# A change to a kernel

A Trainium2 kernel in raw Bass. Each change is traced through the code before it is run; then its result is given, and at the end why.

## The inputs

From the reference program:

~~~python
D_MODEL = 1024
BATCH = 1
SEQ = 512
DEPTH = 2
N_MEM = 256
N_MIXERS = 2
N_A = (DEPTH + 1) // 2
N_B = DEPTH // 2
MIX_WIDTH = D_MODEL
MEM_HEADS = 4
MEM_HEAD_DIM = MIX_WIDTH // 4 // MEM_HEADS
MEM_WIDTH = MEM_HEADS * MEM_HEAD_DIM
MIXER_WIDTH = MIX_WIDTH - MEM_WIDTH
GLA_HEADS = 4
GLA_DV = MIXER_WIDTH // GLA_HEADS
GLA_DK = GLA_DV // 2
GLA_HK = GLA_HEADS * GLA_DK
GLA_GATE_RANK = 16
GLA_GATE_TAU = 16.0
GLA_CHUNK = 64
GLA_IN = 2 * GLA_HK + MIXER_WIDTH + GLA_GATE_RANK + MEM_WIDTH + MIX_WIDTH
DIL_GROUPS = ((128, 1), (512, 4), (2048, 16))
DIL_HEADS = 6
DIL_HEAD_DIM = MIXER_WIDTH // DIL_HEADS
DIL_IN = len(DIL_GROUPS) * 3 * MIXER_WIDTH + MEM_WIDTH + MIX_WIDTH
ROPE_THETA = 500000.0
ROPE_DIM = DIL_HEAD_DIM // 4
NORM_EPS = 1e-6
CTX_LEN = 256
GRID_W = 64
HG_WIDTH = D_MODEL // 2
HG_DIM = 128
HG_HEADS = HG_WIDTH // HG_DIM
CHUNK = 64
DA_WIDTH = D_MODEL // 4
DA_HEADS = 4
DA_V = DA_WIDTH // DA_HEADS
DA_QK = DA_V // 2
Q_BLOCK = 128
FT_GROUPS = 4
def setup_inputs(seed=0):
    out = dict(first_inputs(seed))
    for name, value in second_inputs(seed + 1).items():
        if name != "x":
            out[name + "_2"] = value
    return out
def setup_inputs(seed=0):
    import zlib
    import numpy as np
    out = dict(_drawn_inputs(seed))
    spreads = {}
    factors = {'mem_norm_w': 8.0,
     'norm_w': 2.813,
     'b_gate': 2.694,
     'gla_norm_w': 5.505,
     'norm_g_2': 3.02,
     'hg_lb_logits_2': 8.0,
     'hg_onorm_2': 8.0,
     'da_subln_2': 8.0}
    for name, (base, spread) in spreads.items():
        noise = np.random.default_rng([zlib.crc32(name.encode()), seed]).standard_normal(out[name].shape)
        drawn = base * np.exp(spread * noise) if base else spread * noise
        out[name] = __import__('jax').numpy.asarray(drawn.astype(out[name].dtype))
    for name, factor in factors.items():
        out[name] = (out[name] * factor).astype(out[name].dtype)
    return out
~~~

## The kernel

This version passes the check below. Parts that the changes do not touch are left out, as marked.

~~~python
# ... lines 1 to 4 stand in the diff
import concourse.bass as bass
from concourse import mybir
F32 = mybir.dt.float32
F32R = mybir.dt.float32r
BF16 = mybir.dt.bfloat16
U16 = mybir.dt.uint16
ALU = mybir.AluOpType
ACT = mybir.ActivationFunctionType
AX = mybir.AxisListType.X
# ... lines 14 to 38 left out
        lo, hi = CW[name]
# ... lines 40 to 90 left out
        self.steps, self.count = [], Counter()
    def add(self, kind, *key):
        self.count[kind] += 1
        self.steps.append((kind, self.count[kind], key))
        return self.count[kind]
class Ring:
    def __init__(self, *aps):
        self.aps, self.until, self.busy, self.i = list(aps), [() for _ in aps], [False] * len(aps), 0
    def full(self):
        return all(self.busy)
    def take(self):
        assert not self.full()
        while self.busy[self.i % len(self.aps)]:
            self.i += 1
        j = self.i % len(self.aps)
        self.i += 1
        self.busy[j] = True
        return j, self.aps[j], self.until[j]
    def done(self, j, *points):
        self.until[j], self.busy[j] = points, False
# ... lines 111 to 113 left out
    def wait_ge(self, name, value):
        if self.met.get(name, 0) < value:
            self.met[name] = value
            self.o.wait_ge(self.sems(name), value)
    def wait_all(self, points):
        for name, value in points:
            self.wait_ge(name, value)
# ... lines 121 to 124 left out
    def activation(self, out, in_, func, **kw):
        need = ACT_SET.get(func)
        if need is not None and need != self.loaded:
            self.o.preload_act_table_set(need)
            self.loaded = need
        return self.o.activation(out, in_, func, **kw)
def interleave(jobs, width):
    live, jobs = [], list(jobs)
    while live or jobs:
        while jobs and len(live) < width:
            live.append(jobs.pop(0))
        for j in list(live):
            if next(j, "end") == "end":
                live.remove(j)
def together(lead, follow, rate, start=0):
    for _ in range(start):
        next(follow, None)
    due = 0
    for _ in lead:
        due += rate
        while due >= 1:
            due -= 1
            next(follow, None)
    for _ in follow:
        pass
class Chunk:
    def __init__(self, slot, view, ready, until, loads):
        self.slot, self.view, self.ready, self.until, self.loads = slot, view, ready, until, loads
class Proj:
    def __init__(self, out, pairs, need, until, copies, free):
        self.out, self.pairs, self.need, self.until, self.copies, self.free = out, pairs, need, until, copies, free
        self.n, self.done = 0, []
# ... lines 157 to 162 left out
        self.K, self.V, self.nt, self.q, self.dirs, self.v, self.outs, self.b = K, V, nt, q, dirs, v, outs, bufs
        self.pair, self.turn, self.prod, self.out, self.need, self.vneed = pair, turn, prod, out, need, vneed
        self.state, self.q_ready, self.steps, self.lv, self.am, self.slots = {}, {}, [], {}, {}, {}
        self.gate = None
        self.cum, self.kt, self.dec = {}, {}, {}
def build(nc, A, out, dump=None):
    with ExitStack() as ctx:
        made = {}
        def sem(name):
            if name not in made:
                made[name] = ctx.enter_context(nc.semaphore("s_" + name))
            return made[name]
        PS = ctx.enter_context(nc.psum_tensor("PS", [128, 8, 512], F32))[:, :, :]
        top = [-(-nc.sbuf_base // 32) * 32]
        def at(name, offset, cols, dt=F32):
# ... lines 178 to 185 left out
        MISC = sb("MISC", 128)
        STAT = sb("STAT", 64 * 8)
        X = sb("X", 4096)
        XC = sb("XC", 2048)
        HT = sb("HT", 8 * 768)
        WR = sb("WR", 2 * 4096)
        HNB = sb("HNB", 1024)
        EX = sb("EX", 4096)
        AR_AT = top[0]
        ARN = (nc.sbuf_usable_end - AR_AT) // 4
        AR = at("AR", AR_AT, ARN)
        XSP = nc.dram_tensor("x_spill", (128, 6144), F32, kind="Internal").ap()
        class Arena:
            def __init__(self, base=AR, size=ARN, at=0):
                self.at, self.base, self.size = at, base, size
            def get(self, cols):
                assert self.at + cols <= self.size, (self.at, cols, self.size)
                self.at += cols
                return self.base[:, self.at - cols:self.at]
# ... lines 205 to 212 left out
        MX = EX[:, 0:2048].rearrange("p (i n) -> p i n", i=2)
        hk = lambda k: HT3[:, k, :]
        xt = lambda i: X3[:, i, :] if i < 4 else XC3[:, i - 4, :]
        NBG, GNW, SUBC, LB = MISC[0:96, 0:4], MISC[:, 4:7], MISC[:, 7:9], MISC[:, 9:11]
# ... lines 217 to 228 left out
        def stat(base, size, n):
            j = 8 * (base + (n - 1) % size)
            return STAT[:, j:j + 8]
        bank = lambda b: PS[:, b, :]
        def banks(*ids):
            return Ring(*[bank(b) for b in ids])
        def pair(b):
            return PS[:, b:b + 2, :]
        P = Plan()
# ... lines 238 to 260 left out
        def proj(out_, pairs, chunk, need, until, copies, free=()):
# ... lines 262 to 278 left out
        def tok(act_k, i, chunk, c0, n, ring, need, dst, eng, scale=None, free=(), K=8):
# ... lines 280 to 284 left out
        def feat(act_k, lo, hi, chunk, c0, m, ring, need, dst, eng, scale=None, free=(), K=8):
# ... lines 286 to 317 left out
        ar = Arena()
# ... lines 319 to 321 left out
        ar = Arena()
# ... lines 323 to 326 left out
        th = norms([Norm(MX[:, i, :], [HT3], 128 * i, vec("mem_norm"), None, [("mem", 16)]) for i in range(2)])
# ... lines 328 to 383 left out
        def project_out(BRv, nb, tiles, gain, extra, wout, copy_to, need=None, after=None, taken=()):
# ... lines 385 to 422 left out
        def modulation(l, halves, mbank, tbank, halves_until=(), m_until=(), t_until=()):
            hring, mb, tb = Ring(*halves), Ring(bank(mbank)), Ring(bank(tbank))
            hring.until, mb.until, tb.until = [halves_until, halves_until], [m_until], [t_until]
            for c in range(12):
                w = load(A["w_mod_2"][l][:, 512 * c:512 * c + 512], 8, 512)
                jh, half, h_until = hring.take()
                j, m, until = mb.take()
                for p in proj(m[0:2, :], [(CV[:, k, :], w.view[:, k, :]) for k in range(8)], w, [], until,
                              [("d", half, m[0:2, :], None)], h_until):
                    yield
                mb.done(j, *p.done)
                yield
                j, t, until = tb.take()
# ... lines 436 to 441 stand in the diff
        qkf = ar.get(8 * 512).rearrange("p (f n) -> p f n", f=8)
        VG = ar.get(4 * 768).rearrange("p (i n) -> p i n", i=4)
        LGA = ar.get(4 * 512).rearrange("p (f n) -> p f n", f=4)
        at0 = ar.at
        GL = ar.get(512)
        WGU = ar.get(384)
# ... lines 448 to 460 stand in the diff
                jk, kh, kh_until = b["KH"].take()
                jt, kt, kt_until = b["KT"][d].take()
                js, sp, sp_until = b["SP"][d].take()
                jq, qh, qh_until = b["QH"][d].take()
                jd, dec, dec_until = b["DEC"][d].take()
                H.kt[d], H.dec[d] = kt, dec
                H.state[d] = dict(sp=sp[0:K, 0:nt * V].rearrange("p (i n) -> p i n", n=V), until=sp_until, at={})
                H.slots[d] = (jt, js, jq, jd)
                n = P.add("hp1", H, d, kh[0:K, 0:H.nt * 128], kh_until, dec, dec_until, qh[0:K, 0:nt * 128], qh_until)
                H.cum[d] = ("hp_c", n)
                yield
                n = P.add("hp2", H, d, kh[0:K, 0:128 * nt], qh[0:K, 0:128 * nt])
                H.q_ready[d] = (qh, ("hp_p", n))
                yield
                got = []
                for a in range(0, nt, 4):
                    e = min(nt, a + 4)
                    j, bk, until = H.turn.take()
                    m = P.add("hp3", H, d, a, e, kh, kt, bk, until, kt_until, ("hp_m", n))
                    H.turn.done(j, ("hp_v", m))
                    got.append(("hp_v", m))
                    yield
# ... lines 483 to 489 stand in the diff
                some = H.steps[g0:g0 + per]
                j, bk, until = H.turn.take()
                n = P.add("hp4", H, some, bk, until)
                yield
                for s_, (a, d) in enumerate(some):
                    order = H.dirs[d][3]
                    m = P.add("hp5", H, a, d, bk[0:K, V * s_:V * s_ + V], n)
                    H.state[d]["at"][order[a + 1]] = ("hp_u", m)
                    H.state[d]["last"] = ("hp_u", m)
# ... lines 499 to 506 stand in the diff
            for d in range(len(H.dirs)):
                j, xb, until = H.b["X"][d].take()
                n = P.add("hl1", H, i, d, xb, until)
                H.lv[i][d] = dict(j=j, xb=xb, exped=("hl_e", n))
        def levels_weigh(H, at_):
            i = H.outs[at_]
            for d in range(len(H.dirs)):
                n = P.add("hl2", H, i, d, H.lv[i][d])
                H.lv[i][d]["weighed"] = [("hl_p", n), ("hl_q", n)]
        def levels_multiply(H, i):
            for d in range(len(H.dirs)):
                L = H.lv[i][d]
# ... lines 519 to 522 left out
        def levels_reduce(H, i):
            H.am[i] = []
            for d in range(len(H.dirs)):
                if d:
                    yield
                L = H.lv[i][d]
                jm, M, m_until = H.b["M"].take()
# ... lines 530 to 540 left out
        def output_end(H, i, n, j, bk):
            m = P.add("hoe", H, i, bk, n)
# ... lines 543 to 548 stand in the diff
                if at_ + 1 < len(H.outs):
                    levels_begin(H, at_ + 1)
                yield
                late = i
# ... lines 553 to 558 left out
            n, j, bk = output(H, late)
            output_end(H, late, n, j, bk)
# ... lines 561 to 567 stand in the diff
        th = norms([Norm(X3[:, i, :], [HT3], 128 * i, vec("norm"), None, [("x", 16)]) for i in range(4)])
        r = banks(0, 1, 2, 3, 4, 5, 6, 7)
# ... lines 570 to 593 left out
        for h, H in enumerate(glas):
# ... lines 595 to 615 left out
        ar = Arena(at=first_base)
# ... lines 617 to 624 left out
        th = norms([Norm(X3[:, i, :], [HT3], 128 * i, vec("norm", 8), None, []) for i in range(4)])
# ... lines 626 to 632 left out
        tring = banks(5, 6)
        oring.until[0], tring.until[1] = r.until[1], r.until[0]
        SG, RT, SB, PTb = Ring(*SGs), Ring(*RTs), Ring(*SBs), Ring(*PTbs)
        sall, sall_until = PS[:, 0:3, :], [(("norm_m", 2 * P.count["norm2"]),)]
        lring.until[0] = sall_until[0]
# ... lines 638 to 667 left out
                    def late(sg=sg, jg=jg, n=n, s_=s_, i=i):
                        j, tb, until = tring.take()
                        eng = eng_of(i)
                        turn_counts["q" + eng] += 1
                        m = P.add("qturn", [sg[:, 128 * gg:128 * gg + 128] for gg in range(3)], tb, until, ("rope_d", n),
                                  QK[:, 3 * s_:3 * s_ + 3, 128 * i:128 * i + 128], eng, free)
                        SG.done(jg, ("qturn_p", m))
                        tring.done(j, ("qturn_" + eng, turn_counts["q" + eng]))
                        done.append(tring.until[j][0])
                    yield
            qk_done[h] = done
        class Att:
            pass
        def head_attend(h):
            QK, V_ = qkT[h % 2], VV[h % 2]
            for i in range(4):
# ... lines 684 to 715 left out
                j, ob, until = oring.take()
# ... lines 717 to 752 left out
        def scale_cols(ar, l, j, gc):
            cols = [ar.get(8) for _ in range(2)]
            for who in range(2):
                n = P.add("cols", cols[who], modcol(l, j, who), gc)
            return cols, ("cols", n)
        def add_normed(y, i, GV, need):
# ... lines 759 to 809 stand in the diff
            w2 = A["w_in_2"][l]
            gc = lambda j: gcol(l, j)
            ar = Arena()
            BR = ar.get(6 * 768).rearrange("p (i n) -> p i n", i=6)
            FTT = ar.get(2 * 768).rearrange("p (f n) -> p f n", f=2)
            base = ar.at
            cols, cneed = scale_cols(ar, l, 1, gc(0))
            th = norms([Norm(xt(i), [HT3], 128 * i, cols[i // 4], modcol(l, 0, i // 4), [cneed, *xneed]) for i in range(6)])
# ... lines 818 to 825 stand in the diff
                lring.until[b_] = (("norm_m", 2 * P.count["norm2"]),)
            w = load(w2[:, 2560:3072], 8, 512)
            for i in range(6):
# ... lines 829 to 836 left out
                j, tb, until = tring.take()
# ... lines 838 to 849 left out
            for who, (n, name, tiles0, off) in enumerate(((T, "k_dft", 0, 0), (TC, "k_dftc", 4, 512))):
# ... lines 851 to 863 left out
                for f in range(2):
                    j, bk, until = tring.take()
                    p = proj_now(bk[:, 0:n], [(cs64[:, 128 * c:128 * c + 128], PQ[:, c, f, 0:n]) for c in range(2)], None, ready, until,
                                 [(eng_of(f), FTT[:, f, off:off + n], bk[:, 0:n], None)])
# ... lines 868 to 875 stand in the diff
                    if b_:
                        return X[:, 768 * n:768 * n + 768] if n < 5 else XC[:, 768 * (n - 5):768 * (n - 4)]
# ... lines 878 to 898 stand in the diff
                w = load([(0, 128, w2[:, 128 * h:128 * h + 128]), (128, 128, w2[:, 1536 + 128 * h:1536 + 128 * h + 128]),
                          (256, 128, w2[:, 2048 + 128 * h:2048 + 128 * h + 128])], 8, 384)
# ... lines 901 to 923 left out
                w = load([(0, 128, w2[:, 512 + 128 * h:512 + 128 * h + 128]), (128, 128, w2[:, 1024 + 128 * h:1024 + 128 * h + 128])], 8, 256)
                yield
# ... lines 926 to 976 stand in the diff
            GV, gneed = residual_rows(ar, l, 2, gc(1))
            ON = vec("hg_onorm", l, 1)
# ... lines 979 to 990 left out
            TT = 128 * nt
# ... lines 992 to 995 left out
            HH = [k3(HR[:, 8 * TT * p_:8 * TT * (p_ + 1)], 8) for p_ in range(2)]
            xar = Arena(EX, 4096)
            cols, cneed = scale_cols(xar, l, 4, gc(2))
            tmps = [xar.get(512) for _ in range(2)]
            th = norms([Norm(xt(i), HH, 128 * i, cols[i // 4], modcol(l, 3, i // 4), [cneed]) for i in range(nt)], tmps)
# ... lines 1001 to 1098 left out
        def pe_program(e):
            mm = lambda o, l, r, start, stop: e.o.matmul(o, l, r, start=start, stop=stop, skip_group_check=True)
            def turn(bk, ins):
                for i, a in enumerate(ins):
                    m = e.o.transpose(bk[0:a.shape[1], 128 * i:128 * i + a.shape[0]], a, ident[0:a.shape[0], 0:a.shape[0]])
                return m
            def group(o, pairs):
                for i, (l, r) in enumerate(pairs):
                    m = mm(o, l, r, i == 0, i == len(pairs) - 1)
                return m
# ... lines 1109 to 1112 left out
                e.o.drain().then_inc(sem("fence"))
# ... lines 1114 to 1170 left out
            def hl3(n, H, i, d, L, until):
                k = H.dirs[d][0]
                x3 = L["xb"][0:H.K, :].rearrange("p (l n) -> p l n", l=7)
                sv = L["S"].rearrange("p b n -> p (b n)").rearrange("p (l n) -> p l n", l=8)
# ... lines 1175 to 1179 left out
            def ho(n, H, i, bk, until):
                e.wait_all(until)
                pairs = [(Am, H.v[i]) for _, Am, _ in H.am[i]]
                for _, _, ready in H.am[i]:
                    e.wait_ge(*ready)
                for d in range(len(H.dirs)):
                    if i in H.state[d]["at"]:
                        e.wait_ge(*H.state[d]["at"][i])
                        e.wait_ge(*H.q_ready[d][1])
                        pairs.append((H.q_ready[d][0][0:H.K, 128 * i:128 * i + 128], H.state[d]["sp"][:, i, :]))
                group(bk[:, 0:H.V], pairs).then_inc(sem("ho"))
            def qturn(n, ins, tb, until, ready, to, eng, free):
                e.wait_ge(*ready)
                e.wait_all(until)
                turn(tb, ins).then_inc(sem("qturn_p"))
# ... lines 1195 to 1200 left out
            def da_t(n, a, x, lo, hi, tb, until, eng):
                e.wait_ge("da_e", x)
                e.wait_all(until)
                turn(tb, [a.p[:, 128 * j:128 * j + 128] for j in range(lo, hi)]).then_inc(sem("da_t"))
            def da_o(n, a, x, groups, ob, until, to):
                e.wait_all(groups)
                e.wait_all(until)
                group(ob[:, 0:128], [(a.t[:, 128 * j:128 * j + 128], a.v[j]) for j in range(a.nk)]).then_inc(sem("da_o"))
            def rr(n, gv, cl, dg, c):
                b = (n - 1) % 2
                e.wait_ge("rr_a" if b else "rr_d", (n - 1) // 2)
# ... lines 1212 to 1233 stand in the diff
                    for sp_, (lo, hi) in enumerate(spans):
                        p = ubank[q_, sp_][1]
                        for kk in range(2):
                            k = 2 * c + kk
                            first = c == 0 and kk == 0 and not (sp_ == 1 and q_ % 2 == 1)
# ... lines 1239 to 1251 left out
            return dict(setup=setup, fence=fence, norm2=norm2, pj0=pj0, pj1=pj1, ma_s=ma_s, ma_t=ma_t, ma_o=ma_o, turn=turn_, mod=mod,
                        gl=gl, hp3=hp3, hp4=hp4, hl3=hl3, ho=ho, qturn=qturn, da_s=da_s, da_t=da_t, da_o=da_o, rr=rr, df_s=df_s,
                        df_t=df_t, df_o=df_o, up=up, dn=dn, dump=dumped(e))
        def act_program(e):
            def rstd(st, n, count, name, v):
                e.wait_ge(name, v)
                e.activation(st[:, n:2 * n], st[:, 0:n], ACT.Ln, scale=1.0 / count, bias=eps).then_inc(sem(name))
                e.wait_ge(name, v + 1)
                e.activation(st[:, n:2 * n], st[:, n:2 * n], ACT.Exp, scale=-0.5).then_inc(sem(name))
# ... lines 1261 to 1270 left out
                e.o.drain().then_inc(sem("fence"))
# ... lines 1272 to 1344 left out
            def qturn(n, ins, tb, until, ready, to, eng, free):
                if eng == "a":
# ... lines 1347 to 1349 left out
                    e.activation(to, tb[:, 0:128 * w].rearrange("p (g n) -> p g n", g=w), ACT.Copy).then_inc(sem("qturn_a"))
            def da_x(n, a):
# ... lines 1352 to 1354 left out
                e.activation(p, p, ACT.Exp, bias=st[:, 1:2], accum_out=st[:, 2:3]).then_inc(sem("da_e"))
            def da_t(n, a, x, lo, hi, tb, until, eng):
                if eng == "a":
                    e.wait_ge("da_t", n)
                    e.wait_all(a.t_until)
                    e.activation(a.t[:, 128 * lo:128 * hi], tb[:, 0:128 * (hi - lo)], ACT.Copy).then_inc(sem("da_ca"))
            def fnorm(n, i):
                st = stat(28, 4, n)
                e.activation(HNB, X3[:, i, :], ACT.Square, accum_out=st[:, 0:1]).then_inc(sem("fn_a"))
                rstd(st, 1, D, "fn_a", 3 * n - 2)
            def rr(n, gv, cl, dg, c):
                if n % 2 == 0:
                    e.wait_ge("rr_p", 4 * n)
                    e.activation(gv, bank(1), ACT.Copy).then_inc(sem("rr_a"))
            def an(n, y, x, gv, need):
                st = stat(32, 4, n)
                e.wait_all(need)
# ... lines 1372 to 1393 stand in the diff
                e.activation(kf, lg, ACT.Sigmoid, scale=-1.0).then_inc(sem("hg_s"))
                e.activation(lg, lg, ACT.Sigmoid).then_inc(sem("hg_s"))
            def hq(n, q, ready):
# ... lines 1397 to 1404 left out
            def cv(n, o, src, ready, until):
                e.wait_ge(*ready)
                e.wait_all(until)
                e.activation(o[:, 0], src, ACT.Copy).then_inc(sem("cv_a"))
# ... lines 1409 to 1414 left out
            def gt_end(n, late, a_until):
                hi, lo, v, m, _ = late
# ... lines 1417 to 1422 left out
        def dve_program(e):
            tt, ts, stt, copy = e.o.tensor_tensor, e.o.tensor_scalar, e.o.scalar_tensor_tensor, e.o.tensor_copy
# ... lines 1425 to 1468 left out
                e.o.drain().then_inc(sem("fence"))
# ... lines 1470 to 1653 left out
            def da_t(n, a, x, lo, hi, tb, until, eng):
# ... lines 1655 to 1662 left out
            def da_o(n, a, x, groups, ob, until, to):
                e.wait_ge("da_o", n)
                e.wait_ge("da_r", x)
                ts(to, ob[:, 0:128], stat(20, 8, x)[:, 3:4], None, ALU.mult).then_inc(sem("da_f"))
            def fnorm(n, i):
# ... lines 1668 to 1671 left out
            def rr_c(n, to, m, g):
                tt(to, m, g, ALU.mult).then_inc(sem("rr_c"))
            def rr(n, gv, cl, dg, c):
                e.wait_ge("rr_c", c)
                for k in range(4):
                    e.wait_ge("rr_p", 4 * (n - 1) + k - 1)
                    ts(dg[k % 2], ident, cl[:, k:k + 1], None, ALU.mult).then_inc(sem("rr_g"))
                if n % 2:
                    e.wait_ge("rr_p", 4 * n)
                    copy(gv, bank(0)).then_inc(sem("rr_d"))
            def cols(n, to, m, g):
                stt(to, m, 1.0, g, ALU.add, ALU.mult).then_inc(sem("cols"))
            def an(n, y, x, gv, need):
                st = stat(32, 4, n)
                e.wait_ge("an_a", 3 * n)
                e.wait_all(need)
# ... lines 1688 to 1717 stand in the diff
            def hg(n, lg, kf, low, onem, ready, free):
                e.wait_ge("hg_s", 2 * n - 1)
                ts(kf, kf, onem, None, ALU.mult).then_inc(sem("hg_k"))
                e.wait_ge("hg_s", 2 * n)
                ts(lg, lg, onem, low, ALU.mult, ALU.add).then_inc(sem("hg_u"))
                e.wait_ge("hg_u", n)
                ts(lg, lg, 1e-19, None, ALU.max).then_inc(sem("hg_l"))
            def cv(n, o, src, ready, until):
                e.wait_ge(*ready)
                e.wait_ge("cv_a", n)
                tt(o[:, 1], src, o[:, 0].bitcast(F32), ALU.subtract).then_inc(sem("cv_d"))
            def gt(n, v, pg, pu, up_n, until, late, a_until):
# ... lines 1730 to 1732 left out
                tt(v, v, pu, ALU.mult).then_inc(sem("gt_m"))
            def gt_end(n, late, a_until):
                hi, lo, v, m, _ = late
                e.wait_ge("gt_h", m)
                tt(lo, v, hi.bitcast(F32), ALU.subtract).then_inc(sem("gt_l"))
            def dn(n, o, ac, tk, bk, need, y, first, before):
                e.wait_ge("dn", n)
                if first:
                    copy(y, bk).then_inc(sem("dn_d"))
                else:
                    e.wait_ge("dn_d", before)
# ... lines 1744 to 1750 stand in the diff
            def fence(n):
                e.o.drain().then_inc(sem("fence"))
                e.wait_ge("fence", 4 * n)
            def hp2(n, H, d, kh, qh):
                e.wait_ge("hp_x", n)
                tt(qh, H.q, qh, ALU.mult).then_inc(sem("hp_p"))
# ... lines 1757 to 1765 left out
        def sp_program(e):
            def setup(n):
                for to, src in CONST_LOADS:
                    e.o.dma_start(to, src).then_inc(sem("const"), 16)
                e.o.dma_start(MX, A["mem"].rearrange("o (i p) n -> p (o i) n", p=128)).then_inc(sem("mem"), 16)
                e.o.dma_start(X3, A["x"].rearrange("o (i p) n -> p (o i) n", p=128)).then_inc(sem("x"), 16)
                e.o.dma_start(XC3, A["ctx_2"].rearrange("o (i p) n -> p (o i) n", p=128)).then_inc(sem("xc"), 16)
# ... lines 1773 to 1776 left out
            def ld(n, name, to, src, fences, need):
# ... lines 1778 to 1783 left out
            def store(n, fences):
# ... lines 1785 to 1787 left out
                e.wait_ge("dump", 16 * P.count["dump"])
# ... lines 1789 to 1793 left out
        rows = {"mem_norm": A["mem_norm_w"].rearrange("(a n) -> a n", n=128),
# ... lines 1795 to 1808 left out
        CONST_LOADS += [(LAMR[:, 128 * l:128 * l + 128],
                         A["da_lambda_2"][l:l + 1].rearrange("o a n -> o (a n)").broadcast_to([128, 128])) for l in range(2)]
        CONST_N = 16 * len(CONST_LOADS)
# ... lines 1812 to 1818 stand in the diff
            for kind, n, key in P.steps:
                if kind in handlers:
# ... lines 1821 to 1824 left out
def kernel(**inputs):
# ... lines 1826 to 1830 left out
    arrays, A = {}, {}
    for name in _INS:
        a = _np.ascontiguousarray(inputs[name])
        arrays[f"in_{name}"] = a
        A[name] = nc.dram_tensor(f"in_{name}", a.shape, _mybir.dt.from_np(a.dtype), kind="ExternalInput").ap()
    for name, a in zip(("k_const", "k_dft", "k_dftc", "k_mask"), shape_tables()):
        arrays[name] = a
        A[name] = nc.dram_tensor(name, a.shape, _mybir.dt.from_np(a.dtype), kind="ExternalInput").ap()
# ... lines 1839 to 1842 left out
~~~

## The check

Each version is built for the chip and then run in the instruction-level simulator with its race detector on. The run must end, and the outputs must be finite and agree with the reference within bounds. A version can fail by a data race, a semaphore race, a deadlock, NaN or inf, wrong values, a read of memory that it has not written, or a refusal by the build. The simulator fills memory that was never written with NaN and refuses most reads of bytes that still belong to an earlier tile.

## Change 1, to the kernel above

~~~diff
--- before.py
+++ after.py
@@ -1,4 +1,5 @@
 import math
+import itertools
 from collections import Counter
 from contextlib import ExitStack
 import numpy as np
@@ -436,6 +437,7 @@
                 n = P.add("mod", l, c, half, t, until, p)
                 hring.done(jh, ("mod_t", n))
                 tb.done(j, ("mod_d", n))
+            return mb.until[0], tb.until[0]
         ar = Arena(at=first_base)
         BR1 = ar.get(4096).rearrange("p (i n) -> p i n", i=4)
         QM1 = ar.get(1024).rearrange("p (f n) -> p f n", f=2)
@@ -448,13 +450,16 @@
         TMP = ar.get(2 * 512).rearrange("p (f n) -> p f n", f=2)
         PBs, PTs = [ar.get(256) for _ in range(4)], [ar.get(256) for _ in range(4)]
         ar.at = at0
-        def rec_bufs(ar, K, V, nt, nd, mask):
+        def rec_bufs(K, V, nt, nd, mask, early, late):
             TT = 128 * nt
-            both = dict(X=[Ring(*[ar.get(7 * 128) for _ in range(2)]) for _ in range(nd)], KH=Ring(ar.get(TT)),
-                        M=Ring(*[ar.get(1024) for _ in range(2)]), A=Ring(*[ar.get(128) for _ in range(2 * nd)]),
-                        mask=ar.get(512 * nd).bitcast(BF16), mask_need=mask)
-            return [dict(both, KT=[Ring(ar.get(K * nt)) for _ in range(nd)], SP=[Ring(ar.get(nt * V)) for _ in range(nd)],
-                         QH=[Ring(ar.get(TT)) for _ in range(nd)], DEC=[Ring(ar.get(8)) for _ in range(nd)]) for _ in range(2)]
+            def own(get):
+                return dict(KT=[Ring(get(K * nt)) for _ in range(nd)], SP=[Ring(get(nt * V)) for _ in range(nd)],
+                            QH=[Ring(get(TT)) for _ in range(nd)], DEC=[Ring(get(8)) for _ in range(nd)])
+            both = dict(KH=Ring(early(TT)), mask=early(512 * nd).bitcast(BF16), mask_need=mask)
+            first = own(early)
+            both.update(X=[Ring(*[late(7 * 128) for _ in range(2)]) for _ in range(nd)], M=Ring(*[late(1024) for _ in range(2)]),
+                        A=Ring(*[late(128) for _ in range(2 * nd)]))
+            return [dict(both, **first), dict(both, **own(late))]
         def prepare(H):
             K, V, nt, b = H.K, H.V, H.nt, H.b
             for d, (k, lg, rev, order) in enumerate(H.dirs):
@@ -483,7 +488,6 @@
                 b["KH"].done(jk, ("hp_t", m))
                 H.state[d]["kt_ready"] = got[-1]
                 H.steps += [(a, d) for a in range(nt - 1)]
-            levels_begin(H, 0)
             H.steps.sort()
             per = 512 // V
             for g0 in range(0, len(H.steps), per):
@@ -499,8 +503,6 @@
                     b["KT"][d].done(H.slots[d][0], ("hp_g", n))
                     b["DEC"][d].done(H.slots[d][3], ("hp_u", m))
                 H.turn.done(j, ("hp_u", m))
-            levels_weigh(H, 0)
-            yield
         def levels_begin(H, at_):
             i = H.outs[at_]
             H.lv[i] = {}
@@ -543,6 +545,8 @@
             H.out.done(j, ("hoe", m))
         def recur(H):
             late = None
+            levels_begin(H, 0)
+            levels_weigh(H, 0)
             for at_, i in enumerate(H.outs):
                 levels_multiply(H, i)
                 end = (late, *output(H, late)) if late is not None else None
@@ -561,7 +565,7 @@
             for d in range(len(H.dirs)):
                 H.b["SP"][d].done(H.slots[d][1], ("ho", n))
                 H.b["QH"][d].done(H.slots[d][2], ("ho", n))
-        gb = rec_bufs(ar, 96, 192, 4, 1, ("mask", 16))
+        gb = rec_bufs(96, 192, 4, 1, ("mask", 16), Arena(at=ar.at + 5768).get, ar.get)
         n = P.count["fence"]
         P.add("ld", "mask", gb[0]["mask"].bitcast(U16), A["k_mask"][:, 0:1024], n, ())
         P.add("ld", "wgu", WGU[0:16, :], A["w_gate_up"].rearrange("o a n -> (o a) n"), n, ())
@@ -759,51 +763,42 @@
             P.add("an", y, xt(i), GV[:, 0 if i < 4 else 1, :], need)
         arp = con("arope").rearrange("p (c i a n) -> p c i a n", c=2, i=4, a=2)
         cs64 = con("cs64")
-        RATE = (1.05, 1.35)
+        RATE, FILL = ((1.2, 1.05, 1.05, 1), (0.8, 1.35, 1.35, 1)), ((0.4, 0.75), (0, 0.9))
         xneed = [("xc", 16)]
         spilled = [0]
-        def attention_stage(l, both, nt, QKT, DV, BR):
-            sring, tring = Ring(pair(0), pair(2)), banks(4, 5)
-            PA, PTb = Ring(*PAs), Ring(*PTds)
-            def job(i, h):
-                lat = i < 4
-                a = Att()
-                a.keys, a.nk, a.l = ([(0, 512), (512, 768)] if lat else [(512, 768)]), (6 if lat else 2), l
-                while PA.full() or PTb.full():
-                    yield
-                jp, a.p, a.p_until = PA.take()
-                jt, a.t, a.t_until = PTb.take()
-                a.n = []
-                for m_ in range(2):
-                    while sring.full():
-                        yield
-                    j, s_, until = sring.take()
-                    f, o = h // 2, (h % 2) * 64 + 32 * m_
-                    sv = s_.rearrange("p b n -> p (b n)")
-                    n = P.add("df_s", sv, [(QKT[o:o + 32, f, 128 * i:128 * i + 128], QKT[o:o + 32, 2 + f, lo:hi]) for lo, hi in a.keys], until)
-                    yield
-                    a.n.append(P.add("df_x", a, m_, sv, n))
-                    sring.done(j, ("df_e", a.n[-1]))
-                yield
-                n = P.add("df_w", a)
-                yield
-                for lo in range(0, a.nk, 4):
-                    hi = min(a.nk, lo + 4)
-                    j, tb, until = tring.take()
-                    m = P.add("df_t", a, lo, hi, tb, until, n)
-                    tring.done(j, ("df_c", m))
-                yield
-                k0 = 0 if lat else 4
-                j, ob, until = tring.take()
-                n = P.add("df_o", a, [DV[:, k0 + j_, 64 * h:64 * h + 64] for j_ in range(a.nk)], ob, until, m)
-                tring.done(j, ("df_y", n))
-                PTb.done(jt, ("df_o", n))
-                yield
-                n = P.add("df_q", a, n)
-                yield
-                n = P.add("df_f", a, n, BR[:, i, 512 + 64 * h:576 + 64 * h])
-                PA.done(jp, ("df_f", n))
-            return [job(i, h) for i in range(nt) for h in range(4)]
+        def attention_stage(l, tiles, QKT, DV, BR, PAs, PTds, SQ, fill):
+            def finish(a):
+                P.add("df_t", a)
+                fill(a.i)
+                P.add("df_o", a)
+                if a.h == 3:
+                    P.add("df_q", a, SQ)
+            last, ended = None, None
+            for i in tiles:
+                for h in range(4):
+                    a = Att()
+                    a.i, a.h, a.l = i, h, l
+                    a.spans, a.k0, a.nk = ([(0, 512), (512, 768)], 0, 6) if i < 4 else ([(512, 768)], 4, 2)
+                    n = P.count["df_s"]
+                    a.p, a.t = PAs[n % 2], PTds[n % 2]
+                    f, o = h // 2, (h % 2) * 64
+                    a.q = [QKT[o + 32 * m:o + 32 * m + 32, f, 128 * i:128 * i + 128] for m in range(2)]
+                    a.k = [QKT[o + 32 * m:o + 32 * m + 32, 2 + f, :] for m in range(2)]
+                    a.v = [DV[:, a.k0 + j, 64 * h:64 * h + 64] for j in range(a.nk)]
+                    a.o, a.rows = BR[:, i, 512 + 64 * h:576 + 64 * h], BR[:, i, 512:768]
+                    P.add("df_s", a)
+                    P.add("df_x", a)
+                    fill(i)
+                    P.add("df_w", a)
+                    if last:
+                        finish(last)
+                    fill(i)
+                    if ended:
+                        P.add("df_f", ended)
+                    ended = last if last and last.h == 3 else None
+                    last = a
+            finish(last)
+            P.add("df_f", last)
         for l in range(2):
             both = l == 0
             nt = 6 if both else 4
@@ -818,8 +813,9 @@
             U = ar.get(6 * 256).rearrange("p (i n) -> p i n", i=6)
             QKT = ar.get(4 * 768).rearrange("p (f n) -> p f n", f=4)
             DV = ar.get(6 * 256).rearrange("p (i n) -> p i n", i=6)
+            PAs, PTds = [ar.get(1536) for _ in range(2)], [ar.get(768) for _ in range(2)]
+            early_at = ar.at
             SG, RT = Ring(*[ar.get(512) for _ in range(2)]), Ring(*[ar.get(1024) for _ in range(2)])
-            PAs, PTds = [ar.get(1536) for _ in range(3)], [ar.get(768) for _ in range(3)]
             PQ = ar.get(2 * 2 * 512).rearrange("p (c f n) -> p c f n", c=2, f=2)
             lring, tring = banks(0, 1, 2, 3), banks(4, 5)
             for b_ in range(4):
@@ -868,8 +864,13 @@
                     tring.done(j, *p.done)
                 pq_until = (("pj", p.n),)
             fence()
-            da = attention_stage(l, both, nt, QKT, DV, BR)
-            ar.at = base
+            n = P.count["fence"]
+            P.add("ld", "spill", XSP[:, 0:4096], X, n, ())
+            spilled[0] += 16
+            if both:
+                P.add("ld", "spill", XSP[:, 4096:6144], XC, n, ())
+                spilled[0] += 16
+            ends, ar.at = ar.size, base
             sets = []
             for b_ in range(2):
                 def get(n, b_=b_):
@@ -878,21 +879,25 @@
                     return EX[:, 768 * n:768 * n + 768] if n < 5 else ar.get(768)
                 t6 = [get(n) for n in range(7)]
                 sets.append((t6[0], t6[1:3], t6[3:5], t6[5].rearrange("p (i n) -> p i n", i=6), t6[6].rearrange("p (i n) -> p i n", i=6)))
-            set_until = [(), ()]
-            hb = rec_bufs(ar, 128, 128, 6, 2, ("mask", 16 * (l + 2)))
+            set_until = [(), (("spill", spilled[0]),)]
+            early, beside = Arena(at=early_at), Arena(at=ar.at, size=early_at)
+            def late(cols):
+                return (beside if beside.at + cols <= early_at else early).get(cols)
+            hb = rec_bufs(128, 128, 6, 2, ("mask", 16 * (l + 2)), early.get, late)
+            SQ = AR[:, early.at - 256:early.at]
+            P.add("ld", "mask", hb[0]["mask"].bitcast(U16), A["k_mask"], n, ())
             spans = [(0, 512), (512, 768)]
-            started = set()
             prr = banks(6, 7)
             hpair, hturn, hout = Ring(pair(0), pair(2)), banks(4), banks(5)
             heads = []
             for h in range(4):
                 QF, KF, LG, VH, GH = sets[h % 2]
                 H = Head(128, 128, 6, QF, [(KF[0], LG[0], 0, [4, 5, 0, 1, 2, 3]), (KF[1], LG[1], 1, [5, 4, 3, 2, 1, 0])],
-                         [VH[:, i, :] for i in range(6)], list(range(nt)), hb[h % 2], hpair, hturn, None, hout, [], [])
+                         [VH[:, i, :] for i in range(6)], list(range(nt)), hb[h % 2], hpair, hturn if h else prr, None, hout, [], [])
                 H.to = [BR[:, i, 128 * h:128 * h + 128] for i in range(nt)]
                 H.gate = [GH[:, i, :] for i in range(nt)]
                 heads.append(H)
-            def project(h, w2=w2, both=both, l=l, sets=sets, heads=heads, prr=prr, started=started, th=th, set_until=set_until):
+            def project(h, prep=iter(()), w2=w2, both=both, l=l, sets=sets, heads=heads, prr=prr, th=th, set_until=set_until):
                 QF, KF, LG, VH, GH = sets[h % 2]
                 H = heads[h]
                 free = set_until[h % 2]
@@ -926,51 +931,46 @@
                 for d in range(2):
                     P.add("hl", LG[d], n - 1 + d)
                 H.need += [("hl", P.count["hl"]), ("hg_k", n), ("hq", nq)] + ([] if both else [("qzero", P.count["qzero"])])
-                prep = prepare(H)
                 for i in range(6):
                     j, bk, until = prr.take()
                     p = proj_now(bk[:, 0:256], [(hk(k)[:, 128 * i:128 * i + 128], w.view[:, k, :]) for k in range(8)], w, th, until,
                                  [("a", VH[:, i, :], bk[:, 0:128], None), ("a", GH[:, i, :], bk[:, 128:256], None)], free)
                     prr.done(j, *p.done)
-                    if h:
-                        next(prep)
-                        if i % 3 == 2:
-                            next(prep)
+                    next(prep, None)
+                    if i % 3 == 2:
+                        next(prep, None)
                     yield
                 H.vneed += [p.done[-1]]
                 P.add("hv", GH.rearrange("p i n -> p (i n)"), p.done[-1])
                 H.gneed = ("hv", P.count["hv"])
-                started.add(h)
-                if h == 0:
-                    yield
                 yield from prep
             def main(h, heads=heads, set_until=set_until):
                 yield from recur(heads[h])
                 set_until[h % 2] = (("hoe", P.count["hoe"]), ("ho", P.count["ho"]), ("hl_p", P.count["hl2"]), ("hl_q", P.count["hl2"]))
-            first = project(0)
-            def ahead():
-                while 0 not in started:
-                    next(first)
-                    yield
-            interleave(da[:3] + [ahead()] + da[3:], 4)
+            filling = itertools.chain(project(0), prepare(heads[0]), project(1))
+            due = [0]
+            def fill(i, filling=filling, due=due, l=l):
+                due[0] += FILL[l][i < 4]
+                while due[0] >= 1:
+                    due[0] -= 1
+                    next(filling, None)
+            attention_stage(l, [4, 5, 0, 1, 2, 3] if both else [0, 1, 2, 3], QKT, DV, BR, PAs, PTds, SQ, fill)
+            for _ in filling:
+                pass
             fence()
-            n = P.count["fence"]
-            P.add("ld", "mask", hb[0]["mask"].bitcast(U16), A["k_mask"], n, ())
-            P.add("ld", "spill", XSP[:, 0:4096], X, n, ())
-            P.add("ld", "spill", XSP[:, 4096:6144], XC, n, ())
-            spilled[0] += 32
-            set_until[1] = (("spill", spilled[0]),)
-            interleave([first], 1)
-            def later_mod(set_until=set_until, prr=prr):
-                return modulation(1, [EX[0:2, 512 * i:512 * i + 512] for i in range(2)], 6, 7, set_until[0], prr.until[0], prr.until[1])
+            def later_mod(prr=prr):
+                prr.until[0:2] = yield from modulation(1, [HNB[0:2, 512:1024], XC[0:2, 1536:2048]], 6, 7, (), prr.until[0], prr.until[1])
+            follow = [itertools.chain(prepare(heads[1]), later_mod() if both else ()),
+                      project(2, prepare(heads[2])), project(3, prepare(heads[3])), iter(())]
             for h in range(4):
-                follow = project(h + 1) if h < 3 else later_mod() if both else iter(())
-                together(main(h), follow, RATE[l], 1)
+                together(main(h), follow[h], RATE[l][h], 1)
             fence()
             n = P.count["fence"]
             P.add("ld", "spill", X, XSP[:, 0:4096], n, (("spill", spilled[0]),))
-            P.add("ld", "spill", XC, XSP[:, 4096:6144], n, ())
-            spilled[0] += 32
+            spilled[0] += 16
+            if both:
+                P.add("ld", "spill", XC, XSP[:, 4096:6144], n, ())
+                spilled[0] += 16
             xneed = [("spill", spilled[0])]
             ar.at = base
             Y = ar.get(6 * 1024).rearrange("p (i n) -> p i n", i=6)
@@ -1212,22 +1212,23 @@
                 for k in range(4):
                     e.wait_ge("rr_g", 4 * (n - 1) + k + 1)
                     mm(bank(b)[:, 128 * k:128 * k + 128], ones, dg[k % 2], True, True).then_inc(sem("rr_p"))
-            def df_s(n, sv, pairs, until):
-                e.wait_all(until)
-                c = 0
-                for q, k in pairs:
-                    w = k.shape[1]
-                    m = e.o.matmul(sv[:, c:c + w], q, k, start=True, stop=True)
-                    c += w
+            def df_s(n, a):
+                e.wait_ge("df_e", 2 * (n - 1))
+                for lo, hi in a.spans:
+                    b = 0 if lo == a.spans[0][0] else 1
+                    for m_ in range(2):
+                        m = e.o.matmul(bank(2 * m_ + b)[:, 0:hi - lo], a.q[m_], a.k[m_][:, lo:hi], start=True, stop=True)
                 m.then_inc(sem("df_s"))
-            def df_t(n, a, lo, hi, tb, until, w):
-                e.wait_ge("df_w", w)
-                e.wait_all(until)
-                turn(tb, [a.p[:, 128 * j:128 * j + 128] for j in range(lo, hi)]).then_inc(sem("df_t"))
-            def df_o(n, a, vals, ob, until, c):
-                e.wait_ge("df_c", c)
-                e.wait_all(until)
-                group(ob[:, 0:64], [(a.t[:, 128 * j:128 * j + 128], vals[j]) for j in range(a.nk)]).then_inc(sem("df_o"))
+            def df_t(n, a):
+                e.wait_ge("df_w", n)
+                e.wait_ge("df_c", n - 1)
+                e.wait_ge("df_y", n - 1)
+                for lo in range(0, a.nk, 4):
+                    m = turn(bank(4 + lo // 4), [a.p[:, 128 * j:128 * j + 128] for j in range(lo, min(a.nk, lo + 4))])
+                m.then_inc(sem("df_t"))
+            def df_o(n, a):
+                e.wait_ge("df_c", n)
+                group(bank(5)[:, 256:320], [(a.t[:, 128 * j:128 * j + 128], a.v[j]) for j in range(a.nk)]).then_inc(sem("df_o"))
             def up(n, o, c, HH, ubank, spans, need):
                 e.wait_all(need)
                 for q_ in range(4):
@@ -1372,22 +1373,23 @@
                 e.wait_ge("an_y", n - 4)
                 e.activation(HNB, y, ACT.Square, accum_out=st[:, 0:1]).then_inc(sem("an_a"))
                 rstd(st, 1, D, "an_a", 3 * n - 2)
-            def df_x(n, a, m_, sv, s):
-                st = stat(36, 8, a.n[0])
-                e.wait_ge("df_m", n)
-                e.wait_all(a.p_until)
-                e.activation(a.p[:, 768 * m_:768 * m_ + 128 * a.nk], sv[:, 0:128 * a.nk], ACT.Exp, bias=st[:, m_:m_ + 1],
-                             scale=32.0 ** -0.5, accum_out=st[:, 2 + m_:3 + m_]).then_inc(sem("df_e"))
-            def df_t(n, a, lo, hi, tb, until, w):
+            def df_x(n, a):
+                st = stat(36, 8, n)
+                e.wait_ge("df_t", n - 2)
+                for m_ in range(2):
+                    e.wait_ge("df_m", 2 * n - 1 + m_)
+                    sv = PS[:, 2 * m_:2 * m_ + 2, :].rearrange("p b n -> p (b n)")[:, 0:128 * a.nk]
+                    e.activation(a.p[:, 768 * m_:768 * m_ + 128 * a.nk], sv, ACT.Exp, bias=st[:, m_:m_ + 1], scale=32.0 ** -0.5,
+                                 accum_out=st[:, 2 + m_:3 + m_]).then_inc(sem("df_e"))
+            def df_t(n, a):
                 e.wait_ge("df_t", n)
-                e.wait_all(a.t_until)
-                e.activation(a.t[:, 128 * lo:128 * hi], tb[:, 0:128 * (hi - lo)], ACT.Copy).then_inc(sem("df_c"))
-            def df_q(n, a, o):
-                st = stat(44, 8, n)
-                e.wait_ge("df_y", o)
-                e.wait_ge("df_f", n - 8)
-                e.activation(a.p[:, 64:128], a.p[:, 0:64], ACT.Square, accum_out=st[:, 0:1]).then_inc(sem("df_q"))
-                rstd(st, 1, 64, "df_q", 3 * n - 2)
+                e.wait_ge("df_o", n - 2)
+                for lo in range(0, a.nk, 4):
+                    hi = min(a.nk, lo + 4)
+                    m = e.activation(a.t[:, 128 * lo:128 * hi], bank(4 + lo // 4)[:, 0:128 * (hi - lo)], ACT.Copy)
+                m.then_inc(sem("df_c"))
+            def df_q(n, a, sq):
+                rstd(stat(44, 8, n), 4, 64, "df_q", 4 * n - 2)
             def hg(n, lg, kf, low, onem, ready, free):
                 e.wait_ge(*ready)
                 e.wait_all(free)
@@ -1688,30 +1690,36 @@
                 stt(y, y, st[:, 1:2], gv, ALU.mult, ALU.mult).then_inc(sem("an_y"))
                 e.wait_ge("an_y", n)
                 tt(x, x, y, ALU.add)
-            def df_x(n, a, m_, sv, s):
-                st = stat(36, 8, a.n[0])
-                e.wait_ge("df_s", s)
-                e.wait_ge("df_w", AN_W[id(a)] - 4)
-                e.o.tensor_reduce(st[:, m_:m_ + 1], sv[:, 0:128 * a.nk], AX, ALU.max).then_inc(sem("df_v"))
-                e.wait_ge("df_v", n)
-                ts(st[:, m_:m_ + 1], st[:, m_:m_ + 1], -(32.0 ** -0.5), None, ALU.mult).then_inc(sem("df_m"))
+            def df_x(n, a):
+                st = stat(36, 8, n)
+                e.wait_ge("df_s", n)
+                for m_ in range(2):
+                    sv = PS[:, 2 * m_:2 * m_ + 2, :].rearrange("p b n -> p (b n)")[:, 0:128 * a.nk]
+                    e.o.tensor_reduce(st[:, m_:m_ + 1], sv, AX, ALU.max).then_inc(sem("df_v"))
+                    e.wait_ge("df_v", 2 * n - 1 + m_)
+                    ts(st[:, m_:m_ + 1], st[:, m_:m_ + 1], -(32.0 ** -0.5), None, ALU.mult).then_inc(sem("df_m"))
             def df_w(n, a):
-                st = stat(36, 8, a.n[0])
-                e.wait_ge("df_e", a.n[1])
+                st = stat(36, 8, n)
+                e.wait_ge("df_e", 2 * n)
                 e.o.reciprocal(st[:, 4:6], st[:, 2:4]).then_inc(sem("df_r"))
-                e.wait_ge("df_r", 3 * n - 2)
-                ts(st[:, 5:6], st[:, 5:6], LB[:, a.l:a.l + 1], None, ALU.mult).then_inc(sem("df_r"))
-                e.wait_ge("df_r", 3 * n - 1)
+                e.wait_ge("df_r", 2 * n - 1)
                 p0, p1 = a.p[:, 0:128 * a.nk], a.p[:, 768:768 + 128 * a.nk]
-                ts(p1, p1, st[:, 5:6], None, ALU.mult).then_inc(sem("df_r"))
-                e.wait_ge("df_r", 3 * n)
+                ts(p1, p1, st[:, 5:6], LB[:, a.l:a.l + 1], ALU.mult, ALU.mult).then_inc(sem("df_r"))
+                e.wait_ge("df_r", 2 * n)
                 stt(p0, p0, st[:, 4:5], p1, ALU.mult, ALU.subtract).then_inc(sem("df_w"))
-            def df_o(n, a, vals, ob, until, c):
+            def df_o(n, a):
                 e.wait_ge("df_o", n)
-                copy(a.p[:, 0:64], ob[:, 0:64]).then_inc(sem("df_y"))
-            def df_f(n, a, q, to):
-                e.wait_ge("df_q", 3 * q)
-                ts(to, a.p[:, 0:64], stat(44, 8, q)[:, 1:2], None, ALU.mult).then_inc(sem("df_f"))
+                copy(a.o, bank(5)[:, 256:320]).then_inc(sem("df_y"))
+            def df_q(n, a, sq):
+                st = stat(44, 8, n)
+                e.wait_ge("df_y", 4 * n)
+                tt(sq, a.rows, a.rows, ALU.mult).then_inc(sem("df_q"))
+                e.wait_ge("df_q", 4 * n - 3)
+                e.o.tensor_reduce(st[:, 0:4], sq.rearrange("p (h n) -> p h n", h=4), AX, ALU.add).then_inc(sem("df_q"))
+            def df_f(n, a):
+                e.wait_ge("df_q", 4 * n)
+                v = a.rows.rearrange("p (h n) -> p h n", h=4)
+                tt(v, v, stat(44, 8, n)[:, 4:8].unsqueeze(2).broadcast_to([128, 4, 64]), ALU.mult)
             def qzero(n, q, free):
                 e.wait_all(free)
                 e.o.memset(q, 0.0).then_inc(sem("qzero"))
@@ -1744,7 +1752,7 @@
                     tt(y, y, bk, ALU.add).then_inc(sem("dn_d"))
             return dict(setup=setup, fence=fence, norm1=norm1, norm2=norm2, pj1=pj1, ma_x=ma_x, ma_t=ma_t, ma_f=ma_f, ga=ga, turn=turn_, mod=mod,
                         gl=gl, hp1=hp1, hp2=hp2, hp5=hp5, hl1=hl1, hl2=hl2, hl4=hl4, hoe=hoe, rope_d=rope_d, rope_a=rope_a, qturn=qturn,
-                        da_x=da_x, da_t=da_t, da_o=da_o, fnorm=fnorm, rr_c=rr_c, rr=rr, cols=cols, an=an, df_x=df_x, df_w=df_w, df_o=df_o,
+                        da_x=da_x, da_t=da_t, da_o=da_o, fnorm=fnorm, rr_c=rr_c, rr=rr, cols=cols, an=an, df_x=df_x, df_w=df_w, df_o=df_o, df_q=df_q,
                         df_f=df_f, qzero=qzero, hg=hg, cv=cv, gt=gt, gt_end=gt_end, dn=dn, dump=dumped(e))
         def pool_program(e):
             tt = e.o.tensor_tensor
@@ -1812,7 +1820,6 @@
         lbw = [SC[:, 128 + 8 * i:136 + 8 * i].rearrange("p (d a) -> p d a", d=2) for i in range(6)]
         LAM_AT, LB_AT = (8, 12), 17
         DEC_N = {(id(k_[0]), k_[1]): n_ for kind, n_, k_ in P.steps if kind == "hp1"}
-        AN_W = {id(k_[0]): n_ for kind, n_, k_ in P.steps if kind == "df_w"}
         for engine, wrap, program in ((nc.tensor, Queue, pe_program), (nc.scalar, ActQueue, act_program),
                                       (nc.vector, Queue, dve_program), (nc.gpsimd, Queue, pool_program), (nc.sync, Queue, sp_program)):
             handlers = program(wrap(engine, sem))
~~~

### Trace

1. The hunks, in order.
- `itertools` is imported; `modulation` returns `mb.until[0], tb.until[0]`.
- `rec_bufs` splits its buffers into `early` and `late`. `levels_begin(H, 0)` and `levels_weigh(H, 0)` move from `prepare` to `recur`.
- The GLA stage places early buffers at `ar.at+5768`.
- `attention_stage` becomes straight-line code with `fill`, two PA and two PT buffers, and fixed banks 0 to 5.
- The X/XC spill moves before attention. `late` and `SQ` are carved from `AR`; head 0 turns through `prr`.
- `project` takes `prep`; `later_mod` moves to head 0's follow-up with halves in HNB and XC.
- The df handlers on PE, ACT and DVE get new waits; `df_q` is new on DVE; `AN_W` goes.

2. GLA space. Late: X 1792, M 2048, A 256, own 384+768+512+8=1672, total 5768, exactly the early offset. Early: 512+512+1672=2696. The sum, 8464, equals the old one. GL, WGU, TMP, PBs and PTs cover 512+384+1024+1024+1024=3968 columns from `at0`. The late own set begins at 4096 and early at 5768, so only X, M and A lie over those temporaries. X and M lay over them before too, and X is now written later. `ar.at` ends 2696 lower; a later `ar.get` in the omitted lines would matter, but no printed line shows one.

3. HG space. `base`=4608+1536=6144. The two `cols` take 16, U ends at 7696, QKT at 10768, DV at 12304, PAs at 15376, PTds at 16912=`early_at`. Set 0's VH and GH take 6144 to 7680, over `cols` and U only, below QKT. `early`: KH 768, mask 1024, own 4624, to 23328. `late` from 7680: X to 11264, M to 13312, A to 13824, KT to 15360, SP to 16896. A QH of 768 no longer fits, so both go to `early`, ending at 24864. The two DECs take 16896 to 16912. Old end: 7680+17184=24864, the same, so space holds.

4. Do late buffers hit live QKT, DV, PA or PT? X, M and A are first touched in `recur`; the second own set in `prepare(heads[1])`. Both are issued after the second `fence()`. KH and head 0's buffers lie over SG, RT and PQ, whose uses precede the first fence. `SQ` is 24608 to 24864, inside the second set's QH[1], unused until after that fence. No overlap is live.

5. df buffers and banks. `df_s` n waits `df_e` 2(n-1), so both exps of the previous head have left banks 0 to 3. At n=1 this is 0; n=2 needs 2; n=24 needs 46. For a latent tile, span 0 goes to banks 0 and 2, span 1 to banks 1 and 3; a context tile uses 0 and 2. The two `m_` operands use different row tiles, and the Trainium skill's PSUM page says different row tiles must not write one bank together; here their banks differ. DVE reduces banks 2 and 3 while ACT reads 0 and 1, so no bank collision.

6. Bank 5 holds two transposes (columns 0 to 255) and the output (256 to 319). `df_t` waits `df_c` n-1 and `df_y` n-1; `df_o` waits `df_c` n; the DVE copy waits `df_o` n. So ACT's read, PE's write and DVE's read of that bank are chained. ACT's two copies carry one increment on the last; ScalarE's queue is strict FIFO in the PSUM page. `a.p` reuse waits `df_t` n-2, and `a.t` reuse waits `df_o` n-2.

7. Do the waits point forward? Iteration n emits `df_s`, `df_x`, `df_w` n, then `df_t` and `df_o` n-1. All referenced counts belong to earlier steps. `df_q` comes at h=3's finish; `df_f` comes one iteration later (h=1 of the next tile), and once at the end. Six of each for layer 0, four for layer 1, and `df_y` 4n matches four heads per tile. No cycle appears.

8. Semaphore `df_q`: DVE raises 4n-3 and 4n-2; ACT waits 4n-2, raises 4n-1, waits it, raises 4n. DVE's `df_f` waits 4n before its next `df_q`. Two engines increment, but strictly in turn. `rstd` with n=4 reads `st[:,0:4]` and writes `st[:,4:8]`, which `df_f` broadcasts over 64 columns; the values match the old per-head norm.

9. `df_w`: `df_r` is now two per head, waited at 2n-1 and 2n. `ts(p1, p1, st5, LB, mult, mult)` uses two fp32 pointer scalars, as the Vector state page requires one shared dtype. `df_f` has no increment; its consumers come after the fence's drain.

10. Spill and sets. Layer 0 stores 32, loads to 64; layer 1 stores to 80, loads to 96. Waits ask for each full total. `project(1)` writes X/XC with `free` set to that total. XC is not restored in layer 1, where only four tiles continue.

11. Does `later_mod` write XC columns 1536 to 2047 while the store still reads them? Its `until` is `()`. `project(1)`'s `hg` and ACT copies waited for spill, and the fence after filling joins PE, ACT, DVE and Pool, so the store is complete. Set 1 uses only XC columns 0 to 1535. HNB's upper half is free of printed writers there; hidden `hoe` lines cannot be judged.

12. Rings. `prepare(heads[0])` uses `prr` between the two projections, never beside one. `later_mod` starts from `prr.until` and its return value restores two entries before `project(2)`. `project(2)` starts after `main(0)` set `set_until[0]`; `project(3)` after `main(1)`. The eight `next(prep, None)` calls match 2×(1+1+2) yields, so hp4 follows `vneed`.

13. Weighing. The riskiest new access is the write of XC's tail with an empty `until`, closed by `project(1)`'s spill wait and the fence. The banks, counts and space all close. What remains is in omitted lines, chiefly HNB users and GLA scheduling. The forecast is a pass.

Verdict before the run: it passes the check (chance of passing: 78 in 100).

### Result

The version passed the check. It also gave the right result on a Trainium2 chip.

## Why change 1 passed

A near version failed with a data race:

~~~text
PsumBankConflict: PSUM bank conflict (core 0): DVE READ(PS) and the earlier PE WRITE(PS) both use PSUM bank 7, partitions 0-31, and nothing orders them: the earlier instruction is PE instruction #3298 and engine DVE is only synchronized with PE instructions through #3294.
Prior Instruction I-4314 :  PE Matmult out=[dt.float32@PS_set+3584:[[4096, 128], [1, 512]]] in=[dt.float32@HT_57_set+2304:[[6144, 128], [1, 512]], dt.float32@WR_58_set+1280:[[8192, 128], [1, 128]]] start_tensor_calc=False stop_tensor_calc=False tile_size=(128, 128) tile_position=(0, 0) 
[cut]
~~~

From that version to this one:

~~~diff
--- before.py
+++ after.py
@@ -438,4 +438,5 @@
                 hring.done(jh, ("mod_t", n))
                 tb.done(j, ("mod_d", n))
+            return mb.until[0], tb.until[0]
         ar = Arena(at=first_base)
         BR1 = ar.get(4096).rearrange("p (i n) -> p i n", i=4)
@@ -959,5 +960,5 @@
             fence()
             def later_mod(prr=prr):
-                return modulation(1, [HNB[0:2, 512:1024], XC[0:2, 1536:2048]], 6, 7, (), prr.until[0], prr.until[1])
+                prr.until[0:2] = yield from modulation(1, [HNB[0:2, 512:1024], XC[0:2, 1536:2048]], 6, 7, (), prr.until[0], prr.until[1])
             follow = [itertools.chain(prepare(heads[1]), later_mod() if both else ()),
                       project(2, prepare(heads[2])), project(3, prepare(heads[3])), iter(())]
~~~

The easiest break is the reuse of PSUM banks 6 and 7. The change runs `later_mod` in `follow[0]`, beside `main(0)`, and `project(2, ...)` then takes the same two banks through `prr`. `modulation` wraps them in its own rings, `mb, tb = Ring(bank(mbank)), Ring(bank(tbank))`, so its last `mb.done(j, *p.done)` and `tb.done(j, ("mod_d", n))` never reach `prr.until`. The added `return mb.until[0], tb.until[0]` and `prr.until[0:2] = yield from modulation(...)` copy them over, and the next user of each bank waits for them.

The near version lacks exactly these lines. Its message shows a PE matmul into bank 7 (PS offset 3584, counted in fp32 elements, is 512·7), 512 columns wide, and a DVE read of bank 7 ordered with PE only through #3294, not #3298. The DVE read is likely `modulation`'s `mod` step, since bank 7 is its `tbank`; the printed part of the message does not name it. The wide matmul fits a projection of `project(2)`, whose entry in `prr.until` was stale. The PSUM page says two engines on one bank and quadrant collide. In the code before the change `later_mod` ran after the last `project`, so no `prr` user followed.

The trace in hindsight. The forecast was right. Step 12 decided it, with the copied-back waits of `prr`. Step 2's "Late: X 1792, M 2048, A 256, own" 1672 recounts to 5768, and step 3's 24864 recounts. Step 10's totals of 32, 64, 80 and 96 recount too. Step 8 holds: DVE raises 4n-3 and 4n-2, then ACT raises 4n-1 and 4n, and the waits keep that order. Too strong: step 7's "All referenced counts belong to earlier steps", since ACT's `df_x` waits for `df_m` counts that DVE raises in the same step; no wait asks for a later step, so its "No cycle appears" stands. Step 11 rested on left-out lines for HNB, and step 2 for later `ar.get` calls; the pass settles those doubts for the check, and the chip run gave the right result.

To carry over. When a job that keeps private rings over shared PSUM banks is moved ahead of other users of those banks, with no fence between, check that its final release points are handed back to the ring those users wait on.
